# A change to a kernel

A Trainium2 kernel in Tile. Each change is traced through the code before it is run; then its result is given, and at the end why.

## The inputs

From the reference program:

~~~python
D_MODEL = 1024
BATCH = 1
SEQ = 512
DEPTH = 2
CTX_LEN = 256
GRID_W = 64
D_FF = 2816
N_MOD = 9
EPS = 1e-6
ROPE_BASE = 10000.0
Q_BLOCK = 128
MLA_HEADS = 8
MLA_NOPE = 64
MLA_ROPE = 32
MLA_V = 64
MLA_Q_LORA = 384
MLA_KV_LORA = 256
CONV_CH = 512
CONV_WIDTH = 31
HEAD_DIM = 64
GQA_HEADS = 8
GQA_KV_HEADS = 2
NA_HEADS = 8
WIN_H = 8
WIN_W = 16
EVEN_KV_COLS = MLA_KV_LORA + MLA_ROPE
EVEN_CONV_OFF = EVEN_KV_COLS + MLA_Q_LORA
EVEN_COLS = EVEN_CONV_OFF + 2 * CONV_CH
GQA_KV_W = GQA_KV_HEADS * HEAD_DIM
GQA_Q_W = GQA_HEADS * HEAD_DIM
NA_W = NA_HEADS * HEAD_DIM
ODD_KV_COLS = 2 * GQA_KV_W + 2 * NA_W
ODD_COLS = ODD_KV_COLS + GQA_Q_W + NA_W
MIX_OUT = MLA_HEADS * MLA_V + CONV_CH
kernel_name = "hybrid_conv_mla_gqa_natten_dit_block"
_drawn_inputs = setup_inputs
def setup_inputs(seed: int = 0) -> dict:
    key = jax.random.key(seed)
    k_x, k_c, k_ctx, k_cc, k_layers = jax.random.split(key, 5)
    inputs = {
        "x": jax.random.normal(k_x, (BATCH, SEQ, D_MODEL), jnp.float32),
        "c": jax.random.normal(k_c, (BATCH, D_MODEL), jnp.float32),
        "ctx": jax.random.normal(k_ctx, (BATCH, CTX_LEN, D_MODEL), jnp.float32),
        "c_ctx": jax.random.normal(k_cc, (D_MODEL,), jnp.float32),
    }
    layer_keys = jax.random.split(k_layers, DEPTH)
    for i in range(DEPTH):
        inputs.update(_layer_params(layer_keys[i], i))
    return inputs
def setup_inputs(seed=0):
    import zlib
    import numpy as np
    out = dict(_drawn_inputs(seed))
    spreads = {}
    factors = {'ctx': 3.265,
     'l0_mod_b': 3.49,
     'l0_ffn1_norm': 8.0,
     'l0_mix_norm': 8.0,
     'l0_mla_q_norm': 8.0,
     'l0_mla_w_uq': 3.418,
     'l0_mla_kv_norm': 8.0,
     'l0_mla_q_gain': 8.0,
     'l0_mla_k_gain': 8.0,
     'l0_conv_glu_b': 29.136,
     'l0_conv_dw_b': 30.141,
     'l0_conv_ln_g': 41.557,
     'l0_conv_ln_b': 38.529,
     'l0_ffn2_norm': 8.0,
     'l1_mod_b': 4.047,
     'l1_ffn1_norm': 8.0,
     'l1_mix_norm': 8.0,
     'l1_gqa_q_gain': 26.163,
     'l1_gqa_k_gain': 8.0,
     'l1_na_q_gain': 8.0,
     'l1_na_k_gain': 8.0,
     'l1_na_rpb': 57.869,
     'l1_ffn2_norm': 31.92}
    for name, (base, spread) in spreads.items():
        noise = np.random.default_rng([zlib.crc32(name.encode()), seed]).standard_normal(out[name].shape)
        drawn = base * np.exp(spread * noise) if base else spread * noise
        out[name] = __import__('jax').numpy.asarray(drawn.astype(out[name].dtype))
    for name, factor in factors.items():
        out[name] = (out[name] * factor).astype(out[name].dtype)
    return out
~~~

## The kernel

This version passes the check below. Parts that the changes do not touch are left out, as marked.

~~~python
from contextlib import ExitStack
import numpy as np
import concourse.bass as bass
import concourse.tile as tile
from concourse import mybir
F32 = mybir.dt.float32
F32R = mybir.dt.float32r
I32 = mybir.dt.int32
AF = mybir.ActivationFunctionType
ALU = mybir.AluOpType
AX = mybir.AxisListType
D = 1024
DFF = 2816
NF = DFF // 128
NL = 512
NC = 256
NT = NL + NC
# ... lines 18 to 22 left out
AREA_E = 1566
YW = NL + NC + 45
CW = NL + NC + 15
C1 = NL + 15
MLA_SCALE = 96.0 ** -0.5
HD_SCALE = 64.0 ** -0.5
NEG = -1.0e30
LNREG = ((0, 512, 0), (512, 768, C1))
PEC = (1, 3)
LNS = (5, 6, 7, 8, 9, 11, 13, 15, 23, 29, 30, 31, 32, 33, 34)
HI_ACT = True
# ... lines 34 to 40 stand in the diff
PRE = ()
PRE1 = ()
NKE = lambda nc: nc.vector
OORD = (0, 1, 4, 2, 5, 3, 6, 7)
OSP1 = ((6, 4), (6, 7), (7, 2))
GS = 0
GT = 5
QTV = True
ROPE_E = lambda nc, i: nc.vector
LR, LT, LV = 2, 4, 7
# ... lines 51 to 57 stand in the diff
EVQ = ((1, 3), (1, 2, 3, 4, 5), (1, 3))
NS0 = (0, 0, 1, 1)
EVB = (1, 1)
NQA = ()
BA = 1
SPLIT = (1, 1, 2, 4)
QUART = (3, 4, 6, 7)
QUART6 = (2, 4, 5, 6)
_COLS = {}
def _cols():
    if _COLS:
        return _COLS
    off = 0
    for name, n in (
        ("modb0", 72), ("nrm0", 24), ("selv", 2), ("modb1", 72), ("nrm1", 24), ("sel", 8),
# ... lines 73 to 81 left out
class Kern:
    def __init__(self, tc, es, ins, out, dbg=None):
# ... lines 84 to 87 left out
        self.HA = "D"
# ... lines 89 to 107 left out
        cols = _cols()
# ... lines 109 to 111 left out
        self.small = const.tile([128, cols["_n"][0]], F32, name="small")
# ... lines 113 to 115 left out
        self.rb = const.tile([128, NT], F32, name="rb")
        self.acc = const.tile([128, NT], F32, name="acc")
        self.mod = [const.tile([128, 72, 2], F32, name=f"mod{i}") for i in range(2)]
        self.xs4 = const.tile([128, 32], F32, name="xs4")
        self.am = const.tile([128, 8, 2], F32, name="am")
# ... lines 121 to 129 left out
    def col(self, name):
        o, n = _cols()[name]
        return self.small0[:, o:o + n] if o < FIRST else self.small[:, o:o + n]
# ... lines 133 to 135 left out
    def area(self, tag):
        w = AREA_D if tag in ("D0", "D1") else AREA_E if tag[0] == "D" else AREA_A if tag[0] in "AE" else AREA
        return self.sl.tile([128, w], F32, name=self.nm(tag + "_"), tag=tag)
    def rows(self, tags, w, n=8, per=2):
        if isinstance(tags, str):
            tags = [tags + str(i) for i in range(4)]
        ts = [self.area(t) for t in tags[:(n + per - 1) // per]]
        return [ts[i // per][:, (i % per) * w:(i % per + 1) * w] for i in range(n)]
    def t768(self):
        return self.tmp.tile([128, CW + 1], F32, name=self.nm("t"), tag="t")[:, :NT]
# ... lines 146 to 149 left out
    def stat(self, n):
        if n <= 8:
            return self.sts.tile([128, 8], F32, name=self.nm("sm"), tag="sm")[:, :n]
        return self.st.tile([128, 48], F32, name=self.nm("st"), tag="st")[:, :n]
# ... lines 154 to 157 left out
    def pd(self):
        self.pdn += 1
        return self.pdb() if self.pdn % 3 == 0 else self.pda()
    def p1(self):
        return self.pss.tile([128, 512], F32, name=self.nm("p1"), tag="p1")
    def mm(self, out, l, r, st, sp):
        self.nc.tensor.matmul(out, l.bitcast(F32R), r.bitcast(F32R), start=st, stop=sp)
    def mmf(self, out, l, r, st, sp):
        self.nc.tensor.matmul(out, l, r, start=st, stop=sp)
    def tt(self, o, a, b, op, e=None):
        (e or self.nc.vector).tensor_tensor(o, a, b, op=op)
# ... lines 169 to 174 left out
    def unit(self, src, n, pin=lambda i: i, r=None):
        r = self.raw(src, n) if r is None else r
        hi = self.ws.tile([128, 1024], F32R, name=self.nm("wh"), tag="wh")[:, :n]
        lo = self.ws.tile([128, 1024], F32R, name=self.nm("wl"), tag="wl")[:, :n]
        pin(self.nc.scalar.copy(hi, r))
        pin(self.nc.vector.tensor_tensor(lo, r, hi.bitcast(F32), op=ALU.subtract))
        return hi, lo
# ... lines 182 to 189 left out
    def split(self, hi, lo, src, he="act"):
# ... lines 191 to 197 left out
        self.tt(lo.bitcast(F32R), src, hi, ALU.subtract)
    def rstd(self, ss, n, inv_n, mul=None, pin=lambda i: i, bits=False):
        nc = self.nc
        v = self.stat(n)
        s = self.stat(n)
        r = self.stat(n)
        t = self.stat(n)
        if isinstance(inv_n, float):
            inv_n = [(lambda a: a, inv_n)]
        for sl, iv in inv_n:
            pin(nc.vector.tensor_scalar(sl(v), sl(ss), iv, EPS, op0=ALU.mult, op1=ALU.add))
        if bits:
            pin(nc.vector.tensor_scalar(s.bitcast(I32), v.bitcast(I32), 1, None, op0=ALU.logical_shift_right))
            pin(nc.vector.tensor_scalar(r.bitcast(I32), s.bitcast(I32), -1.0, float(0x5f3759df), op0=ALU.mult, op1=ALU.add))
# ... lines 212 to 214 left out
        for _ in range(3 if bits else 1):
            pin(nc.vector.scalar_tensor_tensor(t, r, -0.5, v, op0=ALU.mult, op1=ALU.mult))
            pin(nc.vector.tensor_tensor(t, t, r, op=ALU.mult))
            pin(nc.vector.scalar_tensor_tensor(r, t, 1.5, r, op0=ALU.add, op1=ALU.mult))
# ... lines 219 to 221 left out
    def rb_from_acc(self, inv_n, nt, t0=0):
        for f in self.rb_steps(inv_n, nt, lambda i: i, self.t768, t0):
            f()
    def rb_steps(self, inv_n, nt, pin, buf, t0=0):
        nc = self.nc
        nt -= t0
        k = nt // 128
        c = {}
        def f0():
            c["ps"] = self.p1()
            for t in range(k):
                ts = slice(t0 + t * 128, t0 + (t + 1) * 128)
                pin(nc.tensor.matmul(c["ps"][:, t:t + 1], self.acc[:, ts], self.ones[:, 0:1], start=True, stop=True))
        def f1():
            r = self.rstd(c["ps"][:, :k], k, inv_n, None, pin, True)
            c["dg"] = buf()[:, :nt]
            pin(nc.vector.tensor_tensor(c["dg"].rearrange("p (t n) -> p t n", n=128), self.col("ident").unsqueeze(1).broadcast_to((128, k, 128)),
                                        r.unsqueeze(2).broadcast_to((128, k, 128)), op=ALU.mult))
        def f2(a, b):
            c[a] = self.p1()[:, 0:b - a]
            pin(nc.tensor.matmul(c[a], self.ones, c["dg"][:, a:b], start=True, stop=True))
        def f3(a, b):
            pin(nc.scalar.copy(self.rb[:, t0 + a:t0 + b], c[a]))
        st = [f0, f1]
        for a in range(0, nt, 512):
            b = min(nt, a + 512)
            st += [lambda a=a, b=b: f2(a, b), lambda a=a, b=b: f3(a, b)]
        return st
    def mod_unit(self):
        nc = self.nc
        L, m = self.mq[0]
        k = self.mk
        if k == 0:
            self.mps = self.p1()
        u = self.area("EEEEDDDD"[k] + "01230123"[k])[:, 0:1024]
        nc.sync.dma_start(u, self.I[f"modw{L}"][k * 128:(k + 1) * 128, m * 1024:(m + 1) * 1024])
        for c in range(4):
            nc.tensor.matmul(self.mps[32 * c:32 * c + 32, 0:256], self.sT[:, k, :], u[:, c * 256:(c + 1) * 256],
                             start=(k == 0), stop=(k == 7), tile_position=(0, 32 * c))
        self.mk += 1
        if self.mk < 8:
# ... lines 263 to 270 stand in the diff
        o = self.mod[L][:, m * 8:(m + 1) * 8, :].rearrange("p (c b) v -> p b c v", c=4)
        mb = self.col(f"modb{L}")[:, m * 8:(m + 1) * 8].rearrange("p (c b) -> p b c", c=4)
        self.tt(o, p2[:, :16].rearrange("p (b c v) -> p b c v", b=2, c=4),
                mb.unsqueeze(3).broadcast_to((128, 2, 4, 2)), ALU.add)
    def mod_col(self, f, u):
        nc = self.nc
        pin = self.pin
        p = self.p1()
        for k in range(8):
# ... lines 280 to 291 stand in the diff
            self.cb = self.cbt()
            nc.sync.dma_start(self.cb, self.I["cB"])
            nc.scalar.activation(self.cb, self.cb, AF.Silu)
        L, m = self.mq[0]
        nv = self.mv(L, m)
        f = m * 8 + self.mk
        u = self.mt()
        nc.sync.dma_start(u, self.I[f"modt{L}"][f - 16 * (L == 0)])
        for v in range(nv):
            o = u
            if v < nv - 1:
                o = self.tmp.tile([128, CW + 1], F32, name=self.nm("t"), tag="t")[:, :512].bitcast(mybir.dt.bfloat16)
            nc.vector.scalar_tensor_tensor(o, u, 1.0, self.cb[:, v * 1024:(v + 1) * 1024], op0=ALU.mult, op1=ALU.mult,
                                           accum_out=self.mod[L][:, f, v:v + 1])
        self.mk += 1
        if self.mk == 8:
            self.mk = 0
            self.mq.pop(0)
            o = self.mod[L][:, m * 8:(m + 1) * 8, :nv]
            self.tt(o, o, self.col(f"modb{L}")[:, m * 8:(m + 1) * 8].unsqueeze(2).broadcast_to((128, 8, nv)), ALU.add)
# ... lines 312 to 317 left out
        while (L, m) in self.mq:
            self.mod_dve()
    def set_am(self, L, j, m):
        g = self.col(f"nrm{L}")[:, j * 8:(j + 1) * 8].unsqueeze(2).broadcast_to((128, 8, 2))
        nv = self.mv(L, m)
        self.stt(self.am[:, :, :nv], self.mod[L][:, m * 8:(m + 1) * 8, :nv], 1.0, g[:, :, :nv], ALU.add, ALU.mult)
    def segs(self, lat_only):
        return ((0, NL, 0),) if lat_only else ((0, NL, 0), (NL, NT, 1))
    def sq_acc(self, d, b, a=0, pin=lambda i: i):
        x = self.xv[d][:, a:b]
        acc = self.acc[:, a:b]
        if d == 0:
            pin(self.nc.scalar.activation(acc, x, AF.Square))
        else:
            t = self.t768()[:, :b - a]
            pin(self.nc.scalar.activation(t, x, AF.Square))
            self.tt(acc, acc, t, ALU.add, self.nc.gpsimd)
    def prep(self, d, lat_only, pin=None):
        for a, b, v in self.segs(lat_only):
            s = self.am[:, d, v:v + 1]
            if pin:
                hi, x = self.xh[d][:, a:b], self.xv[d][:, a:b]
                pin(self.nc.scalar.activation(hi.bitcast(F32R), x, AF.Copy, scale=s))
                pin(self.nc.vector.scalar_tensor_tensor(self.xl[d][:, a:b].bitcast(F32R), x, s, hi, op0=ALU.mult, op1=ALU.subtract))
                continue
            self.pcopy(self.xh[d][:, a:b].bitcast(F32R), self.xv[d][:, a:b], s)
            self.stt(self.xl[d][:, a:b].bitcast(F32R), self.xv[d][:, a:b], s, self.xh[d][:, a:b], ALU.mult, ALU.subtract)
    def prep_rows(self, lat_only):
        W = 514 if lat_only else 770
        self.xh = self.rows("B", W)
        self.xl = self.rows("C", W)
    def prep_shift(self, L, m, lat_only):
        W = 514 if lat_only else 770
        sh = self.mod[L][:, m * 8:(m + 1) * 8, :]
        for d in range(8):
            sd = sh[:, d, 0:1].broadcast_to((128, 2)) if lat_only else sh[:, d, :]
            self.split(self.xh[d][:, W - 2:W], self.xl[d][:, W - 2:W], sd, "dve")
    def shift_cols(self, L, m):
        xs = self.xs4.rearrange("p (k s v) -> p k s v", k=8, s=2)
        self.split(xs[:, :, 0, :], xs[:, :, 1, :], self.mod[L][:, m * 8:(m + 1) * 8, :], "dve")
    def ffn(self, win, wout, lat_only, after, mid=None, late=None, fill=(), raws=(), split=None):
        nc = self.nc
        nt = NL if lat_only else NT
        W = nt + 2
        grp = ((0, 256, 0), (256, 514, 512)) if lat_only else ((0, 512, 0), (512, 770, 512))
        so = 512 + grp[1][1] - grp[1][0] - 2
        og = ((0, 512, 0),) if lat_only else ((0, 512, 0), (512, 768, 512))
        xh, xl = self.xh, self.xl
        xs = self.xs4.rearrange("p (k n) -> p k n", n=4)
        mid = mid or {}
        fill = list(fill)
        raws = list(raws)
        rb = self.rb_steps(1.0 / D, nt, lambda i: i, self.t768)
        rb = rb[:1] + [None] * RBW + rb[1:]
        off = 0
        d0 = 8 if split is None else D0
        if lat_only:
            v2 = lambda p: p.rearrange("p (b n) -> p b n", b=2)[:, :, :256]
            r2 = lambda p: p[:, :512].rearrange("p (b n) -> p b n", b=2)
        else:
            v2 = lambda p: p[:, :768]
# ... lines 379 to 384 stand in the diff
            if not late:
                self.bg()
            p = pt[u] = self.pd()
            g = grp
            if u < n_late:
                kept.append((u, w))
                g = (grp[0], (512, 768, 512))
            for k in range(8):
                ks = slice(k * 128, (k + 1) * 128)
# ... lines 394 to 437 stand in the diff
            self.split(h, l, up[:, :nt])
        def back(d, hh, hl, n, og):
            o = off + d * 128 * n * 128
            w = self.unit(wout[o:o + 128 * n * 128].rearrange("(p q) -> p q", p=128), n * 128)
            p = self.pd()
            for k in range(n):
                ks = slice(k * 128, (k + 1) * 128)
                for i, (l, h) in enumerate(three(w, (hh, hl))):
                    for a, b, o in og:
                        self.mm(p[:, o:o + b - a], l[:, ks], h[k][:, a:b], k == 0 and i == 0, k == n - 1 and i == 2)
            for a, b, o in og:
                v = int(a == NL)
                self.stt(self.xv[d][:, a:b], p[:, o:o + b - a], self.hg[:, d, v:v + 1], self.xv[d][:, a:b], ALU.mult, ALU.add)
        n_late = NLATE if late else 0
# ... lines 452 to 458 stand in the diff
            for i in range(n):
# ... lines 460 to 469 stand in the diff
            last = ci == len(CHUNKS) - 1
            for d in range(8):
                if not (last and d > 5):
                    self.bg()
                if last and d >= d0:
                    back(d, hh, hl, n, og[:1])
                    split(d, 0)
                else:
                    back(d, hh, hl, n, og)
                    if last:
                        after(d)
            if last and d0 < 8:
                for d in range(d0, 8):
                    back(d, hh, hl, n, og[1:])
                    split(d, 1)
            off += 8 * 128 * n * 128
    def set_hg(self, L, m, f):
        nv = self.mv(L, m)
        self.nc.vector.tensor_scalar(self.hg[:, :, :nv], self.mod[L][:, m * 8:(m + 1) * 8, :nv], f, None, op0=ALU.mult)
    def mix_rows(self):
        self.hh = self.rows("B", NT)
        self.hl = self.rows("C", NT)
    def mix_h(self, L, m, segs):
        for d in range(8):
            t = self.t768()
            hh, hl = self.hh[d], self.hl[d]
            for a, b, v in segs:
                self.stt(t[:, a:b], self.xv[d][:, a:b], self.am[:, d, v:v + 1], self.rb[:, a:b], ALU.mult, ALU.mult)
            for a, b, v in segs:
                sh = self.mod[L][:, m * 8 + d, v:v + 1]
                self.nc.scalar.activation(hh[:, a:b].bitcast(F32R), t[:, a:b], AF.Identity, bias=sh)
                self.stt(hl[:, a:b].bitcast(F32R), t[:, a:b], sh, hh[:, a:b], ALU.add, ALU.subtract)
    def sweep(self, src, off, N, kper, tiles, first=None, mid=None):
        nd = (len(tiles) + 1) // 2
        pds = [self.pd() for _ in range(nd)]
        pt = [pds[i // 2][:, (i % 2) * 512:(i % 2) * 512 + N] for i in range(len(tiles))]
        kept = []
        def part(k, kn, w, ts_):
            wh, wl = w
            for kk in range(kn):
                ws = slice(kk * N, (kk + 1) * N)
                for t in ts_:
                    ts = slice(t * 128, (t + 1) * 128)
                    for j, (h, w) in enumerate(((self.hh, wh), (self.hl, wh), (self.hh, wl))):
                        self.mm(pt[t], h[k + kk][:, ts], w[:, ws], k + kk == 0 and j == 0, k + kk == 7 and j == 2)
        for k in range(0, 8, kper):
            kn = min(kper, 8 - k)
            kept.append((k, kn, self.unit(src[:, off + k * N:off + (k + kn) * N], kn * N)))
            part(*kept[-1], tiles[:first])
            if mid and k + kn == 4:
                mid()
        if first is not None:
            for a in kept:
                part(*a, tiles[first:])
        return pt
    def up_tile(self, ps, hi, lo, t, ws, c0, N):
        n = len(ws)
        ts = slice(t * 128, (t + 1) * 128)
        for k in range(n):
            wh, wl = ws[k]
            for j, (h, w) in enumerate(((hi, wh), (lo, wh), (hi, wl))):
                self.mm(ps[:, :N], h[k][:, ts], w[:, c0:c0 + N], k == 0 and j == 0, k == n - 1 and j == 2)
    def pin(self, ins):
        self.tc.keep_in_program_order(ins)
    def flow(self, items, wo, pre):
        nc = self.nc
        pin = self.pin
# ... lines 537 to 540 left out
        N = len(items)
        for i in range(N + LV):
            for o in ORD:
# ... lines 544 to 550 left out
                elif o == "T" and LT <= i < N + LT:
                    P, _, m = st[i - LT]
                    pt = self.pdb()
                    for k in range(m // 128):
                        ks = slice(k * 128, (k + 1) * 128)
                        pin(nc.tensor.transpose(pt[:, ks], P[:, ks], self.col("ident")))
                    PT = self.t768()
                    pin(nc.scalar.copy(PT[:, :m], pt[:, :m]))
                    st[i - LT] = PT
                elif o == "R" and LR <= i < N + LR:
                    P, sm, m = st[i - LR]
                    ri = self.stat(1)
                    pin(nc.vector.reciprocal(ri, sm))
                    pin(nc.gpsimd.tensor_scalar(P[:, :m], P[:, :m], ri, 1.0, op0=ALU.mult, op1=ALU.mult))
                elif o == "M" and i < N:
                    if bias[i] is not None:
                        pin(nc.vector.tensor_tensor(ps[:, 0:256], ps[:, 0:256], bias.pop(i), op=ALU.add))
                    nm = self.stat(1)
# ... lines 569 to 627 left out
    def conv_unit(self, c):
        nc = self.nc
        pp = []
        for gu in range(2):
            wh, wl = self.unit(self.I["wconv"][c * 2 + gu], 1024)
            p = self.pd()
            pp.append(p)
            for k in range(8):
                ks = slice(k * 128, (k + 1) * 128)
# ... lines 637 to 639 left out
        sg = self.t768()
# ... lines 641 to 667 left out
    def conv_taps(self, c, lo, hi, pin=lambda i: i):
# ... lines 669 to 678 left out
    def conv_ln(self):
        nc = self.nc
        pin = self.pin
# ... lines 682 to 696 left out
        rb = self.rb_steps(1.0 / 512, NT, pin, self.mt)
        mm = lambda i: (rb[i](), rb[i + 1])[1]
# ... lines 699 to 703 left out
    def conv_act(self):
        nc = self.nc
        ops = []
        for c0, th, tl in ((0, "E0", "E1"), (2, "D2", "D3")):
# ... lines 708 to 718 left out
            lo = self.rows([tl], NT, 2)
# ... lines 720 to 723 left out
    def even_mixer(self):
# ... lines 725 to 738 left out
        pt = self.sweep(self.I["wA"], 0, 288, 3, range(6), 4)
# ... lines 740 to 746 left out
        v2 = lambda a, i: a.rearrange("p (t i) -> p t i", i=2)[:, :, i]
# ... lines 748 to 757 left out
        pt = self.sweep(self.I["wB"], 0, 384, 2, range(6))
# ... lines 759 to 771 left out
        for k, (hi, lo) in enumerate(((X[:, 0:1024], X[:, 1024:2048]), (E3[:, 0:1024], self.mt()))):
# ... lines 773 to 791 left out
        K = [hv(a[:, i * 768:(i + 1) * 768]) for a in Ka for i in range(2)]
        h8 = lambda a: a.rearrange("p (h e) -> p h e", h=8)
        self.tt(kr, kr, v2(rA, 1).unsqueeze(2).broadcast_to((128, 6, 32)), ALU.mult)
        gk = self.col("gkr")
        self.tt(kr[:, 4:6, :], kr[:, 4:6, :], gk.unsqueeze(1).broadcast_to((128, 2, 32)), ALU.mult)
        T = self.rope_tables("gkr", "ropem", 4, 16)
        tm = [self.t768()[:, 0:64].rearrange("p (t j) -> p t j", t=4) for _ in range(4)]
        x1, x2 = kr[:, 0:4, 0:16], kr[:, 0:4, 16:32]
        for i, x in enumerate((x1, x2, x1, x2)):
            self.tt(tm[i], x, T[:, i, :, :], ALU.mult)
        self.tt(x1, tm[0], tm[1], ALU.subtract)
        self.tt(x2, tm[2], tm[3], ALU.add)
# ... lines 804 to 806 left out
        Q = [hv(a[:, i * 768:(i + 1) * 768]) for a in Qa for i in range(2)]
        ws = [self.unit(self.I["wuq"][k], 768) for k in range(3)]
        T = self.rope_tables("gqr", "ropem", 4, 16)
        gq = self.col("gqr")
        for u in range(3):
            qp = Qa[u].rearrange("p (t h e) -> p t h e", t=2, e=96)
            qn, qr = qp[:, :, :, 0:64], qp[:, :, :, 64:96]
            sQ = self.stat(32)
            for i in range(2):
# ... lines 816 to 821 left out
                sq = self.t768()
                nc.scalar.activation(sq, p[:, 0:768], AF.Square)
                nc.vector.tensor_reduce(sQ[:, i * 8:i * 8 + 8], h8(sq[:, 0:512]), axis=AX.X, op=ALU.add)
                nc.vector.tensor_reduce(sQ[:, 16 + i * 8:24 + i * 8], h8(sq[:, 512:768]), axis=AX.X, op=ALU.add)
            rQ = self.rstd(sQ, 32, [(lambda a: a[:, 0:16], 1.0 / 64), (lambda a: a[:, 16:32], 1.0 / 32)], MLA_SCALE)
            rv = lambda a, n: a.rearrange("p (t h) -> p t h", t=2).unsqueeze(3).broadcast_to((128, 2, 8, n))
            self.tt(qr, qr, rv(rQ[:, 16:32], 32), ALU.mult)
            if u == 2:
                self.tt(qr, qr, gq.unsqueeze(1).unsqueeze(1).broadcast_to((128, 2, 8, 32)), ALU.mult)
                self.tt(qn, qn, rv(rQ[:, 0:16], 64), ALU.mult, nc.gpsimd if QNP[u] else None)
                continue
            tm = [self.t768()[:, 0:512].rearrange("p (t h s j) -> p t h s j", t=2, h=8, s=2) for _ in range(2)]
            for i in range(2):
                for s_ in range(2):
                    self.tt(tm[i][:, :, :, s_, :], qr[:, :, :, s_ * 16:s_ * 16 + 16],
                            T[:, 2 * i + s_, 2 * u:2 * u + 2, :].unsqueeze(2).broadcast_to((128, 2, 8, 16)), ALU.mult, ROPE_E(nc, i))
            self.tt(qr[:, :, :, 0:16], tm[0][:, :, :, 0, :], tm[0][:, :, :, 1, :], ALU.subtract)
            self.tt(qr[:, :, :, 16:32], tm[1][:, :, :, 0, :], tm[1][:, :, :, 1, :], ALU.add)
            self.tt(qn, qn, rv(rQ[:, 0:16], 64), ALU.mult, nc.gpsimd if QNP[u] else None)
        V = self.rows("C", 512, 6, 3)
        Kp = [a.rearrange("p (t h e) -> p t h e", t=2, e=96) for a in Ka]
        for t in range(6):
            i = t % 2
            p = self.pd()
# ... lines 846 to 849 left out
            sq = self.t768()
            nc.scalar.activation(sq[:, 0:512], p[:, 0:512], AF.Square)
            if i == 0:
                sK = self.stat(16)
            nc.vector.tensor_reduce(sK[:, i * 8:i * 8 + 8], h8(sq[:, 0:512]), axis=AX.X, op=ALU.add)
            if i:
                rK = self.rstd(sK, 16, 1.0 / 64)
                kn = Kp[t // 2][:, :, :, 0:64]
                self.tt(kn, kn, rK.rearrange("p (t h) -> p t h", t=2).unsqueeze(3).broadcast_to((128, 2, 8, 64)), ALU.mult, QN_E(nc))
        for c in (0, 2):
            self.conv_taps(c, 0, 31)
        bufs = [self.rows(t, NT, 4) for t in (["B0", "B1"], ["B3", "C3"], ["E2", "E3"])]
        def quarter(h, j, pin=self.pin):
            kth, ktl, qth, qtl = (b[0:96, :] for b in bufs[h % 3])
            p = (self.p1() if pin == self.pin else self.pd())[0:96, 0:384]
            nat, hi, lo = (K, kth, ktl) if j < 2 else (Q, qth, qtl)
            t0 = (j % 2) * 3
            cs = slice(t0 * 128, t0 * 128 + 384)
            hi, lo = hi[:, cs], lo[:, cs]
            for t in range(3):
                pin(nc.tensor.transpose(p[:, t * 128:(t + 1) * 128], nat[t0 + t][:, h, :], self.col("ident")))
# ... lines 871 to 875 left out
            f = lambda: pin(nc.vector.scalar_tensor_tensor(lo.bitcast(F32R), p, g, hi, op0=ALU.mult, op1=ALU.subtract))
            if pin == self.pin and LO_LATER:
                return f
            f()
        mu = self.pd()
        for a, b, o in LNREG:
            for c in range(4):
                nc.tensor.matmul(mu[:, a:b], self.ones, self.cv[c][:, o:o + b - a], start=c == 0, stop=c == 3)
        nc.scalar.activation(self.rb, mu[:, 0:NT], AF.Copy, scale=-1.0 / 512)
        for j in (2, 3, 0, 1):
            quarter(0, j, lambda i: i)
        ln = self.conv_ln()
# ... lines 888 to 899 stand in the diff
        orow = {}
        def mk(h, t):
            gs, n = (((0, 512, 0), (512, 768, 512)), 768) if t < 4 else (((512, 768, 0),), 256)
            kt0, nk = (0, 6) if t < 4 else (4, 2)
            def S():
                kth, ktl, qth, qtl = (b[0:96, :] for b in bufs[h % 3])
                ts = slice(t * 128, (t + 1) * 128)
                s = self.pda()
                for j, (q, k) in enumerate(((qth, kth), (qtl, kth), (qth, ktl))):
                    for a, b, o in gs:
# ... lines 910 to 918 left out
            if Q3 and h == 0 and t == 0:
                ex.append(lambda: quarter(0, 3))
            if 1 <= t <= 4 and h < 7:
                ex.append(lambda: quarter(h + 1, t - 1))
            if h * 6 + t in OSP:
                ex.append(lambda: done.update({OSP.index(h * 6 + t): osplit(OSP.index(h * 6 + t), self.pin)}))
            if h * 6 + t in LNS:
                ex.append(ln[LNS.index(h * 6 + t)])
# ... lines 927 to 930 left out
    def rope_q(self, x, T, nh):
        tm = [self.t768()[:, 0:nh * 32].rearrange("p (h j) -> p h j", h=nh) for _ in range(4)]
        x1, x2 = x[:, :, 0:32], x[:, :, 32:64]
        e = (self.nc.vector, self.nc.gpsimd, self.nc.vector, self.nc.gpsimd)
        for i, y in enumerate((x1, x2, x1, x2)):
            self.tt(tm[i], y, T[i].unsqueeze(1).broadcast_to((128, nh, 32)), ALU.mult, e[i])
        self.tt(x1, tm[0], tm[1], ALU.subtract)
        self.tt(x2, tm[2], tm[3], ALU.add, self.nc.gpsimd)
    def head_stats(self, src, dst, sq, nh):
        self.nc.scalar.activation(sq[:, :nh * 64], src, AF.Square)
        self.nc.vector.tensor_reduce(dst, sq[:, :nh * 64].rearrange("p (h e) -> p h e", h=nh), axis=AX.X, op=ALU.add)
    def odd_mixer(self):
# ... lines 943 to 950 left out
        nv = self.rows(["D0", "D1"], 512, 6, 3)
        nq = [h8(D2[:, 512 * t:512 * (t + 1)]) for t in range(3)] + [h8(D3[:, 0:512])]
        cv = D3[:, 512:1280].rearrange("p (t n) -> p t n", t=6)
        bias = self.rows(["E0", "E1"], 384, 8, 4)
# ... lines 955 to 963 left out
        W = self.I["wodd"]
        hv = lambda a, n: a.rearrange("p (h e) -> p h e", h=n)
        pt = self.sweep(W, 0, 512, 2, range(4))
        sq_ = self.stat(32)
        for t in range(4):
            (nc.scalar.copy if t in EVQ[0] else nc.vector.tensor_copy)(cq[t], hv(pt[t], 8))
            self.head_stats(pt[t], sq_[:, t * 8:(t + 1) * 8], self.t768(), 8)
        pt = self.sweep(W, 4096, 256, 4, range(6))
        sk_ = self.stat(12)
        for t in range(6):
            nc.vector.tensor_copy(ck[:, t], hv(pt[t][:, 0:128], 2))
            nc.scalar.copy(cv[:, t], pt[t][:, 128:256])
            self.head_stats(pt[t][:, 0:128], sk_[:, t * 2:(t + 1) * 2], self.t768(), 2)
# ... lines 977 to 979 left out
        self.tt(ck, ck, rk.rearrange("p (t h) -> p t h", t=6).unsqueeze(3).broadcast_to((128, 6, 2, 64)), ALU.mult)
        for t in range(4):
            self.rope_q(ck[:, t], [T[:, i, t, :] for i in range(4)], 2)
        self.tt(ck[:, 4:6], ck[:, 4:6], self.col("gqk").unsqueeze(1).unsqueeze(1).broadcast_to((128, 2, 2, 64)), ALU.mult)
        T = self.rope_tables("gqq", "ropeh", 4, 32)
        for t in range(4):
            self.tt(cq[t], cq[t], rq[:, t * 8:(t + 1) * 8].unsqueeze(2).broadcast_to((128, 8, 64)), ALU.mult)
            self.rope_q(cq[t], [T[:, i, t, :] for i in range(4)], 8)
        tb = self.t768()[:, :128]
        nc.sync.dma_start(tb, self.I["nag"])
        self.tt(self.nagq, tb[:, 0:64], tb[:, 64:128], ALU.mult)
        pt = self.sweep(W, 6144, 512, 2, range(6))
        snk = self.stat(48)
        for t in range(6):
            (nc.scalar.copy if t in EVQ[1] else nc.vector.tensor_copy)(nk[t], hv(pt[t], 8))
            self.head_stats(pt[t], snk[:, t * 8:(t + 1) * 8], self.t768(), 8)
        rnk = self.rstd(snk, 48, 1.0 / 64)
        for t in range(6):
            self.tt(nk[t], nk[t], rnk[:, t * 8:(t + 1) * 8].unsqueeze(2).broadcast_to((128, 8, 64)), ALU.mult, NKE(nc))
            self.tt(nk[t], nk[t], self.nagq.unsqueeze(1).broadcast_to((128, 8, 64)), ALU.mult, NKE(nc))
        pt = self.sweep(W, 14336, 512, 2, range(4))
# ... lines 1001 to 1016 left out
        def gq_split(h, pin):
# ... lines 1018 to 1021 left out
                gk[h] = self.ws.tile([128, 1024], F32R, name=self.nm("wh"), tag="wh")[:, 0:512]
            pv = gk[h].rearrange("p (t s e) -> p t s e", t=4, s=2)
            hs = slice(h * 64, (h + 1) * 64)
            xs = ((slice(0, 3), A0[:, 0:1536].rearrange("p (t n) -> p t n", t=3)[:, :, hs]), (slice(3, 4), A1[:, 0:512].rearrange("p (t n) -> p t n", t=1)[:, :, hs]))
            for ts, x in xs:
                pin(nc.gpsimd.tensor_scalar(pv[:, ts, 0, :], x, 1.0, 1.0, op0=ALU.mult, op1=ALU.mult))
            def f():
                for ts, x in xs:
                    pin(nc.vector.tensor_tensor(pv[:, ts, 1, :], x, pv[:, ts, 0, :].bitcast(F32), op=ALU.subtract))
# ... lines 1031 to 1053 left out
        pt = self.sweep(W, 10240, 512, 2, range(6), None, gqa_T)
# ... lines 1055 to 1069 left out
        def na_split(h, j):
# ... lines 1071 to 1074 left out
            if j < 2:
                kv = kp[:, j * 384:(j + 1) * 384].rearrange("p (t s e) -> p t s e", t=3, s=2)
                x = nkr[j][:, :, hs]
                hi, lo = kv[:, :, 0, :], kv[:, :, 1, :]
            else:
# ... lines 1080 to 1083 left out
                hi, lo = qv[:, 0, ts], qv[:, 1, ts]
# ... lines 1085 to 1112 left out
        def mkn(h, b):
# ... lines 1114 to 1126 left out
            def B():
                tm = tms[len(cnt) % 3]
                cnt.append(0)
                self.pin(nc.gpsimd.tensor_tensor(tm, bias[h][:, y0:y0 + 256], mask[:, b, :], op=ALU.add))
# ... lines 1131 to 1137 left out
        orow = {}
        def osplit(j, pin=plain):
            if j not in done:
                n = OORD.index(j)
                a_ = "A0 A1 A2 A3 E0 E1".split()[n // 3 * 2:n // 3 * 2 + 2]
                if n % 3 == 0:
                    orow[n // 3] = self.rows(a_, 512, 6, 3)
                hi, lo = orow[n // 3][n % 3], orow[n // 3][3 + n % 3]
                o = Og[j] if j < 4 else On[j - 4]
                pin(nc.scalar.copy(hi.bitcast(F32R), o))
                f = lambda: pin(nc.vector.tensor_tensor(lo.bitcast(F32R), o, hi, op=ALU.subtract))
                done[j] = (hi, lo)
# ... lines 1150 to 1153 left out
        def add(it, ex):
            items.append((it[0], it[1], it[2], ex) + tuple(it[3:]))
        L = lambda f, *a: (lambda: f(*a))
        for t in range(4):
            add(mkg(0, t), [L(na_split, 0, j) for j in range(4) if NS0[j] == t] + [L(na_quarter, 0, j) for j in range(4) if j + 1 == t])
        for h in range(8):
# ... lines 1160 to 1163 left out
            for i, q in enumerate(seq):
# ... lines 1165 to 1168 left out
                if h == 0 and i == 0:
                    ex.append(L(na_quarter, 0, 3))
# ... lines 1171 to 1173 left out
                if h < 6:
                    if i == GS:
                        ex.append(L(gq_split, h + 2, P_))
                    if i == GT:
                        ex.append(L(gq_T, h + 2, P_))
                if (h, i) in OSP1:
                    ex.append(L(osplit, OORD[OSP1.index((h, i))], P_))
                add(it[int(q[1])], ex)
# ... lines 1182 to 1186 left out
    def mix_out(self, wo, ops, L, lat_only, after):
        nc = self.nc
        nt = NL if lat_only else NT
        for d in range(8):
            nc.scalar.dma_start(self.xv[d][:, :nt], self.I["xs"][:, d, :nt])
        for d in range(8):
            wh, wl = self.pre.pop(0) if self.pre else self.unit(wo[d], 1024)
            p = self.pd()
            for n, k in enumerate(KORD):
                ks = slice(k * 128, (k + 1) * 128)
                oh, ol = ops[k]
                for i, (w, h) in enumerate(((wh, oh), (wh, ol), (wl, oh))):
                    for a, b, v in self.segs(lat_only):
                        self.mm(p[:, a:b], w[:, ks], h[:, a:b], n == 0 and i == 0, n == 7 and i == 2)
            for a, b, v in self.segs(lat_only):
                self.stt(self.xv[d][:, a:b], p[:, a:b], self.mod[L][:, 40 + d, v:v + 1], self.xv[d][:, a:b], ALU.mult, ALU.add)
# ... lines 1203 to 1207 left out
    def build(self):
        nc = self.nc
        I = self.I
        self.mk = 0
        order = (1, 0, 2, 4, 3, 5, 7, 6, 8)
        self.mq = [(L, m) for L in range(2) for m in order][1:]
        self.xv = self.rows("A", NT)
        raws, cols = [], []
        for d in range(8):
            cols.append(self.area(f"D{d - 2}")[:, 0:1024] if 2 <= d < 6 else self.mt())
            nc.sync.dma_start(cols[d], I["modp"][d])
            nc.sync.dma_start(self.xv[d], I["xT"][:, d, :])
# ... lines 1220 to 1236 stand in the diff
            def gate(m):
                self.need(L, m)
                self.set_hg(L, m, 0.5)
            def spill(d, segs=self.segs(False)):
                for a, b, v in segs:
                    self.sq_acc(d, b, a)
                    if not (last and v):
                        nc.gpsimd.dma_start(I["xs"][:, d, a:b], self.xv[d][:, a:b])
            segs = self.segs(False)
            def halves(d, v):
                spill(d, segs[v:v + 1])
# ... lines 1248 to 1262 stand in the diff
            self.xv = self.rows("D" if last else "A", nt)
            self.need(L, 7)
            self.set_am(L, 2, 7)
            self.need(L, 6)
            self.prep_rows(last)
            self.prep_shift(L, 6, last)
            def after_mix(d):
                self.prep(d, last)
                self.sq_acc(d, nt)
            self.mix_out(I[f"wo{L}"], ops, L, last, after_mix)
            self.dump(f"mx_{L}")
            def mid2():
                if not last:
# ... lines 1276 to 1279 left out
                    self.prep_shift(1, 0, False)
            def after2(d):
                if last:
                    nc.scalar.dma_start(self.out[:, d, :], self.xv[d])
                else:
                    self.prep(d, False)
                    self.sq_acc(d, NT)
            self.ffn(I[f"win{L}b"], I[f"wout{L}b"], last, after2, {0: lambda: gate(8), 2: mid2})
# ... lines 1288 to 1295 left out
def _wout(w):
    w = w.reshape(NF, 128, 8, 128)
    o, f0 = [], 0
    for n in CHUNKS:
        for d in range(8):
            o.append(w[f0:f0 + n, :, d].transpose(1, 0, 2).reshape(-1))
# ... lines 1302 to 1309 left out
def _rope(dim):
# ... lines 1311 to 1314 left out
    col = (t % 64).astype(np.float32)
    ang = np.concatenate([row[:, None] * inv, col[:, None] * inv], axis=-1).astype(np.float32)
# ... lines 1317 to 1329 left out
def _mask():
    m = np.full((128, 4, 32, 8), NEG, np.float32)
    st = (0, 8, 24, 32)
    for b in range(4):
        for c in range(16):
            col = 16 * b + c
            s = min(max(col - 8, 0), 48) - st[b]
            m[c * 8:(c + 1) * 8, b, s:s + 16, :] = 0.0
    return m.reshape(128, -1)
def layout(a):
# ... lines 1340 to 1342 left out
    r["xT"] = np.ascontiguousarray(tok.T.reshape(8, 128, NT).transpose(1, 0, 2))
# ... lines 1344 to 1351 left out
    cols = _cols()
    small = np.zeros((128, cols["_n"][0]), np.float32)
    def put(name, v):
        o, n = cols[name]
        small[:v.shape[0] if v.ndim == 2 else 128, o:o + n] = v
    rep = lambda v: np.broadcast_to(v, (128, v.shape[0]))
    for L in range(2):
# ... lines 1359 to 1420 left out
def build(nc, arrays, dbg=()):
    ins = {}
    for n, v in arrays.items():
        ins[n] = nc.dram_tensor("in_" + n, v.shape, mybir.dt.from_np(v.dtype), kind="ExternalInput").ap()
    out = nc.dram_tensor("out_0", (128, 8, NL), F32, kind="ExternalOutput").ap()
    ins["xs"] = nc.dram_tensor("xs", (128, 8, NT), F32).ap()
# ... lines 1427 to 1440 left out
~~~

## The check

Each version is built for the chip and then run in the instruction-level simulator with its race detector on. The run must end, and the outputs must be finite and agree with the reference within bounds. A version can fail by a data race, a semaphore race, a deadlock, NaN or inf, wrong values, a read of memory that it has not written, or a refusal by the build. The simulator fills memory that was never written with NaN and refuses most reads of bytes that still belong to an earlier tile. Tile gives a tile its slot at its first write; tiles of one tag take their slots in the order in which the code first writes them, while other ready work may be reordered; a deadlock over slots is found when the kernel is built.

## Change 1, to the kernel above

~~~diff
--- before.py
+++ after.py
@@ -34,7 +34,7 @@
 LO_LATER = True
 CONVHI = "pool"
 KORD = (0, 1, 2, 5, 3, 4, 7, 6)
-OSP = (38, 41, 44)
+OSP = (24, 36, 46)
 QNP = (0, 0, 0)
 Q3 = 0
 QN_E = lambda nc: nc.vector
@@ -51,7 +51,7 @@
 ORD = "SLTXRHMUVB"
 HD = 0
 FIRST = 98
-NLATE = 3
+NLATE = 2
 D0 = 4
 RBD = 4
 RBW = 1
@@ -263,8 +263,11 @@
             return
         self.mk = 0
         self.mq.pop(0)
-        msb = self.t768()
-        nc.vector.tensor_copy(msb[:, :256], self.mps[:, 0:256])
+        self.msb = self.t768()
+        nc.vector.tensor_copy(self.msb[:, :256], self.mps[:, 0:256])
+    def mod_end(self):
+        L = m = 0
+        msb = self.msb
         p2 = self.p1()
         for b in range(2):
             self.mmf(p2[:, b * 8:b * 8 + 8], msb[:, b * 128:(b + 1) * 128], self.col("sel"), True, True)
@@ -280,12 +283,15 @@
             g = 32 * (k % 4)
             pin(nc.tensor.matmul(p[g:g + 32, 0:128], self.sT[:, k, :], u[:, k * 128:(k + 1) * 128], start=k < 4, stop=k > 3, tile_position=(0, g)))
         m = self.t768()[:, 0:128]
+        self.mcol = {**getattr(self, "mcol", {}), f: m}
         pin(nc.vector.tensor_copy(m, p[:, 0:128]))
+    def mod_sel(self, f):
+        nc = self.nc
+        pin = self.pin
+        m = self.mcol.pop(f)
         q = self.p1()[:, 0:2]
         pin(nc.tensor.matmul(q, m, self.col("selv"), start=True, stop=True))
-        o = self.mod[0][:, 8 + f, :]
-        pin(nc.vector.tensor_scalar(o, q, self.col("modb0")[:, 8 + f:9 + f], None, op0=ALU.add))
-        pin(nc.vector.tensor_scalar(self.am[:, f, :], o, 1.0, self.col("nrm0")[:, f:f + 1], op0=ALU.add, op1=ALU.mult))
+        pin(nc.vector.tensor_scalar(self.am[:, f, :], q, self.b1[:, f:f + 1], self.col("nrm0")[:, f:f + 1], op0=ALU.add, op1=ALU.mult))
     def mod_dve(self):
         nc = self.nc
         if self.cb is None:
@@ -379,6 +385,7 @@
             r2 = lambda p: p
         pt = {}
         kept = []
+        su = []
         three = lambda w, x: ((w[0], x[0]), (w[0], x[1]), (w[1], x[0]))
         def product(u):
             w = self.unit(win[u], 1024, self.pin if u < n_late else lambda i: i)
@@ -394,44 +401,50 @@
                 for i, (l, x) in enumerate(three(w, (xh, xl))):
                     for a, b, o in g:
                         self.mm(p[:, o:o + b - a], l[:, ks], x[k][:, a:b], k == 0 and i == 0, k == 7 and i == 2)
-                if u and fill:
-                    fill.pop(0)()
-                if u >= max(1, n_late - 1) and rb:
+                if u and rb:
                     f = rb.pop(0)
                     if f:
                         f()
         def head():
+            late[0](0, 0)
+            late[0](1, 0)
+            late[0](0, 1)
             ws = [self.unit(win[u], 1024, self.pin, raws[u]) for u in range(2)]
             for u in range(2):
                 kept.append((u, ws[u]))
                 pt[u] = self.pd()
             for k in range(8):
-                late[0](k)
                 ks = slice(k * 128, (k + 1) * 128)
+                if k > 5:
+                    for f in fill[2 * k - 12:2 * k - 10]:
+                        f()
                 for u in range(2):
+                    late[0](u, k + 2 - u)
                     for i, (l, x) in enumerate(three(ws[u], (xh, xl))):
                         for a, b, o in (grp[0], (512, 768, 512)):
-                            self.mm(pt[u][:, o:o + b - a], l[:, ks], x[k][:, a:b], k == 0 and i == 0, k == 7 and i == 2)
+                            self.pin(nc.tensor.matmul(pt[u][:, o:o + b - a], l[:, ks].bitcast(F32R), x[k][:, a:b].bitcast(F32R),
+                                                      start=k == 0 and i == 0, stop=k == 7 and i == 2))
                 late[1](k)
-        def shifts():
-            late[2]()
-            for u, (wh, wl) in kept:
-                for k in range(8):
-                    ks = slice(k * 128, (k + 1) * 128)
-                    self.mm(pt[u][:, 768:772], wh[:, ks], xs[:, k], k == 0, False)
-                    self.mm(pt[u][:, 768:770], wl[:, ks], xs[:, k, 0:2], False, k == 7)
-        def gate(j, h, l):
-            pg, pu = pt.pop(2 * j), pt.pop(2 * j + 1)
+        def shift_mm(u, k):
+            wh, wl = kept[u][1]
+            ks = slice(k * 128, (k + 1) * 128)
+            self.mm(pt[u][:, 768:772], wh[:, ks], xs[:, k], k == 0, False)
+            self.mm(pt[u][:, 768:770], wl[:, ks], xs[:, k, 0:2], False, k == 7)
+        def gate_mul(j, pin=lambda i: i):
+            r = []
+            for u in (2 * j, 2 * j + 1):
+                r.append(self.t768())
+                pin(nc.vector.tensor_tensor(r2(r[-1]), v2(pt[u]), r2(self.rb), op=ALU.mult))
+            return r
+        def gate(j, h, l, su=None):
+            pg, pu = pt[2 * j], pt[2 * j + 1]
             w2 = self.stat(4)
             for p, o in ((pg, 0), (pu, 2)):
                 if 2 * j + o // 2 < n_late:
                     nc.vector.tensor_reduce(w2[:, o:o + 2], p[:, 768:772].rearrange("p (s v) -> p v s", s=2), axis=AX.X, op=ALU.add)
                 else:
                     nc.vector.tensor_copy(w2[:, o:o + 2], p[:, so:so + 2])
-            sg = self.t768()
-            up = self.t768()
-            self.tt(r2(sg), v2(pg), r2(self.rb), ALU.mult)
-            self.tt(r2(up), v2(pu), r2(self.rb), ALU.mult)
+            sg, up = su or gate_mul(j)
             for a, b, v in self.segs(lat_only):
                 nc.scalar.activation(sg[:, a:b], sg[:, a:b], AF.Silu, bias=w2[:, v:v + 1])
                 self.stt(up[:, a:b], up[:, a:b], w2[:, 2 + v:3 + v], sg[:, a:b], ALU.add, ALU.mult)
@@ -452,7 +465,23 @@
         u = j = 0
         if late:
             head()
-            u = 2
+            rb = [f for f in self.rb_steps(1.0 / D, nt, self.pin, self.t768)]
+            tiny = lambda u, a, b: lambda: [shift_mm(u, k) for k in range(a, b)]
+            hooks = {0: fill[4:6], 1: fill[6:] + rb[:1], 2: [self.mod_end, late[2], rb[1], late[3]], 4: [tiny(0, 0, 4)], 5: [tiny(0, 4, 8)] + rb[2:4],
+                     6: [tiny(1, 0, 4)] + rb[4:], 7: [tiny(1, 4, 8), lambda: su.append(gate_mul(0, self.pin))]}
+            rb = []
+            w = self.unit(win[2], 1024, self.pin)
+            p = pt[2] = self.pd()
+            for c, (a, b, o) in enumerate(grp):
+                for k in range(8):
+                    ks = slice(k * 128, (k + 1) * 128)
+                    for i, (l, x) in enumerate(three(w, (xh, xl))):
+                        self.pin(nc.tensor.matmul(p[:, o:o + b - a], l[:, ks].bitcast(F32R), x[k][:, a:b].bitcast(F32R),
+                                                  start=k == 0 and i == 0, stop=k == 7 and i == 2))
+                    for f in hooks.get(c * 8 + k, ()):
+                        f()
+            late = None
+            u = 3
         for ci, n in enumerate(CHUNKS):
             hh = self.rows(self.HA, nt, n)
             hl = self.rows("E", nt, n)
@@ -460,10 +489,7 @@
                 while u < max(2 * j + 2, n_late):
                     product(u)
                     u += 1
-                if late:
-                    shifts()
-                late = None
-                gate(j, hh[i], hl[i])
+                gate(j, hh[i], hl[i], su.pop() if su else None)
                 j += 1
             if ci in mid:
                 mid[ci]()
@@ -888,12 +914,12 @@
         O = self.rows(["B2", "A3"], NT, 4)
         done = {}
         def osplit(j, pin=lambda i: i):
-            if j < 2:
+            if j > 1:
                 if 0 not in orow:
                     orow[0] = self.rows(["E2", "E3"], NT, 4)
-                hi, lo = orow[0][j], orow[0][2 + j]
+                hi, lo = orow[0][j - 2], orow[0][j]
             else:
-                hi, lo = self.rows([("D0", "D1")[j - 2]], NT, 2)
+                hi, lo = self.rows([("D0", "D1")[j]], NT, 2)
             pin(nc.scalar.copy(hi.bitcast(F32R), O[j]))
             pin(nc.vector.tensor_tensor(lo.bitcast(F32R), O[j], hi, op=ALU.subtract))
             return hi, lo
@@ -1220,17 +1246,18 @@
             if d == 0:
                 raws += [self.raw(I["win0a"][u], 1024) for u in range(2)]
         nc.scalar.dma_start(self.small[:, FIRST:], I["small"][:, FIRST:])
+        self.b1 = self.stat(8)
+        nc.vector.tensor_scalar(self.b1, self.col("modb0")[:, 8:16], 1.0, None, op0=ALU.add)
         nc.vector.tensor_copy(self.identr, self.col("ident"))
         self.prep_rows(False)
-        def first0(d):
-            if d == 0:
-                self.mod_col(0, cols[0])
-            self.prep(d, False, self.pin)
-            if d < 7:
-                self.mod_col(d + 1, cols[d + 1])
-        def shift0():
-            self.shift_cols(0, 0)
-            self.prep_shift(0, 0, False)
+        def first0(step, d):
+            if d > 7:
+                return
+            if step == 0:
+                self.mod_col(d, cols[d])
+            else:
+                self.mod_sel(d)
+                self.prep(d, False, self.pin)
         for L in range(2):
             last = L == 1
             nt = NL if last else NT
@@ -1248,15 +1275,15 @@
                 if v and d == RBD:
                     self.rb_from_acc(1.0 / D, NL)
                     self.mix_rows()
+                if v and d == 7:
                     self.mix_h(L, 3, segs[:1])
-                if v and d == 7:
                     self.rb_from_acc(1.0 / D, NT, NL)
                     self.mix_h(L, 3, segs[1:])
             def ready():
                 self.need(L, 4)
                 self.need(L, 3)
                 self.set_am(L, 1, 4)
-            first = dict(late=(first0, lambda d: self.sq_acc(d, NT, 0, self.pin), shift0), raws=raws, fill=[self.mod_unit] * 8) if L == 0 else {}
+            first = dict(late=(first0, lambda d: self.sq_acc(d, NT, 0, self.pin), lambda: self.shift_cols(0, 0), lambda: self.prep_shift(0, 0, False)), raws=raws, fill=[self.mod_unit] * 8) if L == 0 else {}
             self.ffn(I[f"win{L}a"], I[f"wout{L}a"], False, spill, {0: lambda: gate(2), 2: ready}, split=halves, **first)
             self.dump(f"f1_{L}")
             ops = self.odd_mixer() if last else self.even_mixer()
~~~

### Trace

1. Hunks in order.
 - `OSP` (38,41,44) becomes (24,36,46).
 - `NLATE` 3 becomes 2.
 - `mod_unit` now ends at the copy into `self.msb`; `mod_end` holds the rest (one p1 tile, `mod[0]` columns 0-7).
 - `mod_col` stops at the copy `m` (tag t); `mod_sel` makes q (p1) and writes `am[:, f, :]` from `self.b1`; `mod[0][:, 8+f]` is no longer written.
 - `ffn`: `su`; `fill` leaves `product`; `head` is reordered; `shifts` becomes `shift_mm`; `gate_mul` is split from `gate`; unit 2 is written out with hooks.
 - `osplit` exchanges E2/E3 with D0/D1.
 - `build`: `b1` (tag sm), the two-step `first0`, and a later `mix_h` for the latent segment.

2. `first0` trips. Before the loop come mod_col(0), mod_sel(0) with prep(0), and mod_col(1). In trip k, u=0 calls `late[0](0, k + 2)` and u=1 calls `late[0](1, k + 1)`. At k=0 these are mod_col(2), then mod_sel(1) and prep(1). At k=3: mod_col(5), mod_sel(4). At k=5: mod_col(7), mod_sel(6). At k=6: d=8 returns, then mod_sel(7). At k=7: 9 and 8 both return. Matmul k reads `xh[k]`, prepared in trip k-1 or before the loop. Each `mcol.pop(f)` finds its key, written one call or more earlier.

3. Is the `am` value unchanged? Before it was ((q+modb)+1)·nrm; now `b1` = modb+1 and the op gives (q+b1)·nrm. One tensor input is in PSUM and both scalars are [128,1] fp32 from SBUF, so the Trainium skill's limit of one PSUM tensor input holds. `modb0` and `nrm0` lie below FIRST=98, hence in `small0`. `b1` is the only printed sm tile between its write and mod_sel(7); the next are the four in `rstd`, after its last read. Does anything still want `mod[0]` columns 8-15? Field 1 of layer 0 served only to form `am`, and `mq` skips it with `[1:]`; no printed reader remains.

4. p1 slots. The order is p0,q0,p1,p2,q1,...,p7,q6,mps,q7,ps,p2',c0,c512. Suppose two slots. mps follows p7, which `m` frees; q7 follows q6; ps takes q7's slot after am(7); p2' takes the mps slot after the msb copy; c0 takes ps after `rstd`; c512 takes p2' after the `mod[0]` add. Each release comes earlier in code than the matmul that waits for it. No cycle appears.

5. `fill` count: k=6 takes [0:2], k=7 takes [2:4], hook 0 takes [4:6], hook 1 takes [6:], which makes eight. The eighth unit pops (0,0), the head of `mq`, so `L = m = 0` in `mod_end` is right. D0 to D3 for units 4-7 replace cols[2..5], whose last reader is mod_col(5) in trip 3.

6. Tag t: m(k+1), m(k+2) and one square overlap, about three or four tiles. `rope_q` already keeps four live. Then msb (freed by two matmuls), dg (freed by f2) and the `gate_mul` pair follow. The pool's depth is left out; nothing printed raises the peak above that level.

7. Hooks: `rb_steps` yields f0,f1,f2,f3,f2,f3, six entries. The slices rb[:1], rb[1], rb[2:4], rb[4:] use each once. Keys 0 to 7 all fall in c=0. Hook 2 runs `mod_end`, then `shift_cols`, f1 and `prep_shift`; the c=1 group reads x columns 512:770, so columns 768:770 are written first in code and the tile dependency orders them. `acc` is complete: `late[1](7)` closes `head` before f0.

8. Does `shift_mm` damage partial sums? Its `start` at k=0 clears the has_written bits of the bank holding columns 512:1023, not its data, as the Trainium skill's PSUM page states. The 512:768 group ended in `head`, so nothing accumulates there later. Within 768:772 the wh matmul starts first and wl adds to 768:770; k runs 0-3, then 4-7. `gate_mul` reads the banks after hook 7's `tiny`, and Tile orders accesses to one bank within a tensor.

9. `gate`: for j=0, units 0 and 1 are below n_late=2 and take the `tensor_reduce` of 768:772. For j=1, unit 2 copies `p[:, so:so+2]` with so=512+258-2=768, which the 512:770 group wrote. `su` holds [gate, up] in the order unpacked. u=3 enters the chunk loop, so j=0 runs no product and j=1 runs product(3) with `rb=[]`. Calls without `late` have n_late=0 and the old bound max(1,-1)=1, equal to `if u and rb`.

10. Weights: units 0, 1 and 2 are live together, as with NLATE=3; product(3)'s tile can follow unit 0 after hook 5. Three pd tiles are held, the same number as before. Pinned vector order is lo2, f1, `gate_mul`; `gate_mul` needs rb from f3, whose matmuls precede it on the tensor queue. No pinned instruction waits on a later one.

11. `osplit`: is O ready? O[0] holds heads 0-1, whose last item 11 leaves by about 18, under 24. Heads 2-3 end at item 23, about 30, under 36. Heads 4-5 end at 35, about 42, under 46. E2/E3 is `bufs[2]`, last used by head 5 through item 35, so the first write at 46 is behind it. Indices: j=2 takes rows 0 and 2, j=3 takes 1 and 3, which are disjoint.

12. D0 at item 24 and D1 at 36 are earlier than before (44, then the end). Could an older D0 tile still be read by `ln` up to item 34? `cv` allocation is left out. AREA_E=1566=2·783=2·CW, the width of D2/D3, fits two `cv` rows, which points to `cv` there, with the wider D0/D1 for the padded input of width YW. `mu` reads all `cv` before attention, so that input would be finished. This is inference, and the main residual risk.

13. `mix_h` for the latent segment moves from (4,1) to (7,1). It still reads rb[0:512] from the d=4 call; the later call writes only rb[512:768]. `mix_rows` stays earlier, and first writes to B/C come after the last products. All xv latent rows are final by (4,1).

14. Weighing: every index, bank and slot chain on the printed lines closes. The riskiest new access is the early pinned write into D0 at item 24, closed as far as printed by the complete `cv` reads in `mu` and the area widths. The next is the c=1 read of columns 768:770, closed by hook 2. The forecast is a pass, with deadlock the main alternative.

Verdict before the run: it passes the check (chance of passing: 77 in 100).

### Result

The version passed the check.

## Why change 1 passed

A near version read memory that it had not written, or went out of bounds:

~~~text
RuntimeError: Attempt to read data for sbuf tensor B1_17_146 (id: 36) accessed memory that's uninitialized
~~~

From that version to this one (the hunks that bear on the fault; 9 others are left out):

~~~diff
--- before.py
+++ after.py
@@ -283,15 +283,14 @@
             g = 32 * (k % 4)
             pin(nc.tensor.matmul(p[g:g + 32, 0:128], self.sT[:, k, :], u[:, k * 128:(k + 1) * 128], start=k < 4, stop=k > 3, tile_position=(0, g)))
-        m = self.mcol = self.t768()[:, 0:128]
+        m = self.t768()[:, 0:128]
+        self.mcol = {**getattr(self, "mcol", {}), f: m}
         pin(nc.vector.tensor_copy(m, p[:, 0:128]))
     def mod_sel(self, f):
         nc = self.nc
         pin = self.pin
-        m = self.mcol
+        m = self.mcol.pop(f)
         q = self.p1()[:, 0:2]
         pin(nc.tensor.matmul(q, m, self.col("selv"), start=True, stop=True))
-        o = self.mod[0][:, 8 + f, :]
-        pin(nc.vector.tensor_scalar(o, q, self.col("modb0")[:, 8 + f:9 + f], None, op0=ALU.add))
-        pin(nc.vector.tensor_scalar(self.am[:, f, :], o, 1.0, self.col("nrm0")[:, f:f + 1], op0=ALU.add, op1=ALU.mult))
+        pin(nc.vector.tensor_scalar(self.am[:, f, :], q, self.b1[:, f:f + 1], self.col("nrm0")[:, f:f + 1], op0=ALU.add, op1=ALU.mult))
     def mod_dve(self):
         nc = self.nc
@@ -418,6 +416,9 @@
             for k in range(8):
                 ks = slice(k * 128, (k + 1) * 128)
+                if k > 5:
+                    for f in fill[2 * k - 12:2 * k - 10]:
+                        f()
                 for u in range(2):
-                    late[0](k + 2 - u, u)
+                    late[0](u, k + 2 - u)
                     for i, (l, x) in enumerate(three(ws[u], (xh, xl))):
                         for a, b, o in (grp[0], (512, 768, 512)):
~~~

The easiest break is the order of arguments in the rotated prelude. `first0(step, d)` runs `mod_col` at step 0 and `mod_sel` plus `prep` otherwise. `head` calls `late[0](u, k + 2 - u)`, so u=0 starts column k+2 and u=1 prepares row k+1. With the calls before the loop, `xh[k]` and `xl[k]` are written one trip before matmul k reads them, for k = 1 to 7; row 0 is ready beforehand.

The near version called `late[0](k + 2 - u, u)`. There d is only 0 or 1 and the step never falls below 1, so rows 0 and 1 were prepared in every trip and rows 2 to 7 never. `prep_rows` gives two rows to an area: B0 holds `xh[0]` and `xh[1]`, B1 holds `xh[2]` and `xh[3]`. The matmuls of k=2 are the first to read B1, and the message calls B1 uninitialized. The tensor is named; that the reader is the k=2 matmul is likely.

The keyed `mcol` guards against a second fault. `mod_col(k+2)` runs before `mod_sel(k+1)`, so a single `self.mcol` would hand over the wrong column even with the arguments in order (not run). `pop(f)` prevents that. The deciding rule, every row written before it is read, comes from the code and the simulator's check.

On a chip. No chip run of this version is shown, and a pass in the simulator leaves that open.

The trace in hindsight. The forecast was right. Step 2 decided it: it ran the calls by hand, found rows 1 to 7 prepared in trips 0 to 6, and showed that each `mcol.pop(f)` finds its key. Step 14 ranks D0 at item 24 as the riskiest access, while the near run failed at the row order that step 2 closes.

Step 4 rested on a supposed two p1 slots, step 6 on an unprinted depth of tag t, step 11 on left-out lines that fill `O`, and step 12 on a guess about where `cv` lives, which it marks as inference. The pass settles these doubts for the build and the simulated run: no slot cycle arose and the early D0 and D1 writes did no harm. It does not confirm the guessed layout itself.

To carry over. When a prelude is rotated so that one loop issues the preparation of later rows, match each call's arguments to the callee's parameter order, list which row every trip writes against which row its matmul reads, and check that a value handed between two split stages is keyed when the next producer runs before the consumer.
